# A change to a kernel

A Trainium2 kernel in raw Bass. Each change is traced through the code before it is run; then its result is given, and at the end why.

## The inputs

From the reference program:

~~~python
D_MODEL = 1024
BATCH = 1
SEQ = 512
DEPTH = 1
DEC_BATCH = 1
DEC_SEQ = 1024
PAST_LEN = 128
N_HEADS_ATTN = 8
QK_NOPE_DIM = 64
QK_ROPE_DIM = 32
V_HEAD_DIM = 64
Q_LORA_RANK = 256
KV_LORA_RANK = 128
ROPE_THETA = 10000.0
Q_BLOCK = 128
D_ATTN = N_HEADS_ATTN * V_HEAD_DIM
N_HEADS_SSD = 8
SSD_HEAD_DIM = 64
D_SSD = N_HEADS_SSD * SSD_HEAD_DIM
SSD_GROUPS = 2
D_STATE = 64
D_CONV = 5
CHUNK = 128
CONV_DIM = D_SSD + 2 * SSD_GROUPS * D_STATE
D_MIX = D_ATTN + D_SSD
D_IN_PROJ = Q_LORA_RANK + KV_LORA_RANK + QK_ROPE_DIM + D_SSD + CONV_DIM + 2 * N_HEADS_SSD
N_EXPERTS = 16
CAPACITY_FACTOR = 2
D_EXPERT = 2048
N_MOD = 6
EPS = 1e-6
kernel_name = 'hymba_mla_ssd_ec_moe_encoder'
_drawn_inputs = setup_inputs
def setup_inputs(seed: int = 0) -> dict:
    key = jax.random.key(seed)
    ks = jax.random.split(key, 32)
    f32 = jnp.float32
    nrm = lambda k, shape, sc: jax.random.normal(k, shape, f32) * sc
    gain = lambda k, shape: 1.0 + 0.05 * jax.random.normal(k, shape, f32)
    L = DEPTH
    dt0 = jnp.exp(jax.random.uniform(ks[14], (L, 2, N_HEADS_SSD), f32, math.log(1e-3), math.log(1e-1)))
    return {
        'x_prompt': nrm(ks[0], (BATCH, SEQ, D_MODEL), 1.0),
        'x_sample': nrm(ks[1], (DEC_BATCH, DEC_SEQ, D_MODEL), 1.0),
        'c_prompt': nrm(ks[2], (BATCH, D_MODEL), 1.0),
        'c_sample': nrm(ks[3], (DEC_BATCH, D_MODEL), 1.0),
        'w_ada': nrm(ks[4], (L, D_MODEL, N_MOD * D_MODEL), 0.5 * D_MODEL ** -0.5),
        'b_ada': nrm(ks[5], (L, N_MOD * D_MODEL), 0.01),
        'norm1_w': gain(ks[6], (L, D_MODEL)),
        'w_in': nrm(ks[7], (L, D_MODEL, D_IN_PROJ), D_MODEL ** -0.5),
        'q_norm_w': gain(ks[8], (L, Q_LORA_RANK)),
        'w_uq': nrm(ks[9], (L, Q_LORA_RANK, N_HEADS_ATTN * (QK_NOPE_DIM + QK_ROPE_DIM)), Q_LORA_RANK ** -0.5),
        'kv_norm_w': gain(ks[10], (L, KV_LORA_RANK)),
        'w_ukv': nrm(ks[11], (L, KV_LORA_RANK, N_HEADS_ATTN * (QK_NOPE_DIM + V_HEAD_DIM)), KV_LORA_RANK ** -0.5),
        'attn_norm_w': gain(ks[12], (L, D_ATTN)),
        'conv_w': nrm(ks[13], (L, D_CONV, CONV_DIM), D_CONV ** -0.5),
        'conv_b': nrm(ks[15], (L, CONV_DIM), 0.01),
        'a_log': jnp.log(jax.random.uniform(ks[16], (L, 2, N_HEADS_SSD), f32, 1.0, 16.0)),
        'dt_bias': dt0 + jnp.log(-jnp.expm1(-dt0)),
        'd_skip': gain(ks[17], (L, N_HEADS_SSD)),
        'ssd_norm_w': gain(ks[18], (L, D_SSD)),
        'w_out': nrm(ks[19], (L, D_MIX, D_MODEL), D_MIX ** -0.5),
        'norm2_w': gain(ks[20], (L, D_MODEL)),
        'w_router': nrm(ks[21], (L, D_MODEL, N_EXPERTS), D_MODEL ** -0.5),
        'w_gate': nrm(ks[22], (L, N_EXPERTS, D_MODEL, D_EXPERT), D_MODEL ** -0.5),
        'w_up': nrm(ks[23], (L, N_EXPERTS, D_MODEL, D_EXPERT), D_MODEL ** -0.5),
        'w_down': nrm(ks[24], (L, N_EXPERTS, D_EXPERT, D_MODEL), D_EXPERT ** -0.5),
        'final_norm_w': gain(ks[25], (D_MODEL,)),
    }
def setup_inputs(seed=0):
    import zlib
    import numpy as np
    out = dict(_drawn_inputs(seed))
    spreads = {}
    factors = {'b_ada': 3.719,
     'norm1_w': 3.203,
     'q_norm_w': 8.0,
     'kv_norm_w': 4.241,
     'attn_norm_w': 5.35,
     'conv_b': 8.0,
     'd_skip': 148.817,
     'ssd_norm_w': 4.385,
     'norm2_w': 5.853}
    for name, (base, spread) in spreads.items():
        noise = np.random.default_rng([zlib.crc32(name.encode()), seed]).standard_normal(out[name].shape)
        drawn = base * np.exp(spread * noise) if base else spread * noise
        out[name] = __import__('jax').numpy.asarray(drawn.astype(out[name].dtype))
    for name, factor in factors.items():
        out[name] = (out[name] * factor).astype(out[name].dtype)
    return out
~~~

## The kernel

This version passes the check below. Parts that the changes do not touch are left out, as marked.

~~~python
from contextlib import ExitStack
import concourse.bass as bass
from concourse import mybir
ALU = mybir.AluOpType
ACT = mybir.ActivationFunctionType
AX_X = mybir.AxisListType.X
F32 = mybir.dt.float32
U32 = mybir.dt.uint32
F32R = mybir.dt.float32r
P = 128
D = 1024
KD = D // P
T_OF = (512, 1024)
NT = sum(T_OF) // P
TILES = ((0, 4), (4, 12))
NH, DN, DR, DV = 8, 64, 32, 64
# ... lines 17 to 26 left out
NE, FE = 16, 2048
# ... lines 28 to 33 left out
for _name, _n in (("c", 2 * KD), ("norm1", KD), ("norm2", KD), ("final", KD), ("q_norm", 2), ("kv_norm", 1),
# ... lines 35 to 44 left out
def tile_pipeline(eng, phases):
    least, most = min(ahead for ahead, _ in phases), max(ahead for ahead, _ in phases)
    def alone(t):
        for ahead, step in phases:
            if 0 <= t + ahead < NT:
                step(t + ahead, (t + ahead) % 2, int(t + ahead >= TILES[1][0]))
    lo, hi = (TILES[1][0] - least + 1) // 2, (NT - most) // 2
    for t in range(-most, 2 * lo):
        alone(t)
    with eng.Fori(lo, hi) as i:
        for j in range(2):
            for ahead, step in phases:
                step(i * 2 + (j + ahead), (j + ahead) % 2, 1)
    for t in range(2 * hi, NT - least):
        alone(t)
# ... lines 60 to 80 left out
class Order:
    def __init__(self, eng, sem, base=0):
        self.eng, self.sem, self.base, self.n = eng, sem, base, 0
# ... lines 84 to 87 left out
class Core:
    def __init__(self, nc, ctx, io):
        self.nc, self.ctx, self.io = nc, ctx, io
        self.banks = ctx.enter_context(nc.psum_tensor("banks", [P, 8 * 512], F32))
        self.ps = [self.banks[:, 512 * i:512 * i + 512] for i in range(8)]
        self.masks = self.sbuf("masks", [P, 6, P])
        self.cols = self.sbuf("cols", [P, NCOL])
        self.rows = self.sbuf("rows", [P, NROW])
        self.rope = self.sbuf("rope", [P, 8, 2, 16])
        self.mod = self.sbuf("mod", [P, 6 * KD, 2])
        self.scale1 = self.sbuf("scale1", [P, KD, 2])
        self.scale2 = self.sbuf("scale2", [P, KD, 2])
        self.eps = self.sbuf("eps", [P, 2])
        self.silu_c = self.sbuf("silu_c_cols", [P, KD, 2])
        self.tot = self.sbuf("chunk_decay", [P, NT, 2, 4])
        self.chosen = self.sbuf("chosen", [P, 48], U32)
        self.gates = self.sbuf("gates", [P, 48])
        self.residual, self.normed = self.dram("residual", [NT * P, D]), self.dram("normed", [NT * P, D])
        self.nat = self.dram("latents", [NT, P, NAT])
        self.ssd_in = self.dram("ssd_tiles", [NT, P, RW])
        self.mixed = self.dram("mixed", [NT, P, 8 * P])
        self.sems = {}
        self.ident = self.masks[:, M_ID, :]
    def sbuf(self, name, shape, dtype=F32):
        return self.ctx.enter_context(self.nc.sbuf_tensor(name, shape, dtype))
    def small(self, name, shape, dtype=F32):
        return self.stage.enter_context(self.nc.sbuf_tensor(name, shape, dtype))
    def sem(self, name):
        if name not in self.sems:
            self.sems[name] = self.nc.alloc_semaphore(name)
        return self.sems[name]
    def release(self):
        self.nc.clear_and_free_semaphores(list(self.sems.values()))
        self.nc.all_engine_barrier()
        self.sems = {}
    def col(self, name, k=0):
        a, _ = COLS[name]
        return self.cols[:, a + k:a + k + 1]
    def dram(self, name, shape):
        return self.nc.dram_tensor(name, shape, F32, kind="Internal").ap()
class Arena:
    def __init__(self, tensor, size):
        self.t, self.size = tensor, size
    def at(self, start, *dims):
        n = 1
        for d in dims:
            n *= d
        assert start + n <= self.size, (start, n, self.size)
        v = self.t[:, start:start + n]
        names = ["a", "b", "c", "d"][:len(dims)]
        if len(dims) == 1:
            return v
        return v.rearrange(f"p ({' '.join(names)}) -> p {' '.join(names)}", **dict(zip(names, dims)))
ARENA = 47232
A_NAT = 25984
A_SLAB, A_MODT = 25984, 30080
# ... lines 144 to 150 left out
def mod_columns(nc, core, bank, slab):
    b0, _ = COLS["b_ada"]
    bias = core.cols[:, bass.ds(slab * 4 + b0, 4)].unsqueeze(2).broadcast_to([P, 4, 2])
    return nc.vector.tensor_tensor(core.mod[:, bass.ds(slab * 4, 4), :],
                                   bank[:, 0:P].rearrange("p (q c) -> p q c", q=4)[:, :, 0:2], bias, ALU.add)
def modulated_gain(nc, core, order, name, out, at):
    n0, n1 = COLS[name]
    gain = core.cols[:, n0:n1].unsqueeze(2).broadcast_to([P, KD, 2])
    order.link(nc.vector.tensor_scalar(out[:], core.mod[:, at:at + KD, :], 1.0, None, ALU.add))
    order.link(nc.vector.tensor_tensor(out[:], out[:], gain, ALU.mult))
def load_tile(sp, dst, x_of, g, request, sem):
    return sp.dma_start(dst, x_of[request][0][bass.ds((g - TILES[request][0]) * P, P), :]).then_inc(sem, 16)
# ... lines 163 to 169 left out
FRONT = 15968
def inputs(core, A):
    nc, io, sem = core.nc, core.io, core.sem
    w_hi, w_lo = (core.small(f"w_in_{n}", [P, KD, DIN], F32R) for n in ("high", "low"))
    hT = [core.small(f"h_parts{b}", [P, KD, 2, 256], F32R) for b in range(2)]
    x = [A.at(F_X + D * j, D) for j in range(2)]
    full, junk = A.at(F_FULL, KD, P), A.at(F_FULL, D)
# ... lines 177 to 202 left out
    b_T, b_N, b_Z, b_X, b_S1, b_S2, b_S3 = (core.ps[0], core.ps[1], core.ps[2], core.ps[3:5], core.ps[5], core.ps[6], core.ps[7])
# ... lines 204 to 206 left out
    rows_mm, rows_out, mod_turned, mod_ready = sem("mod_rows_mm"), sem("mod_rows_out"), sem("mod_turned"), sem("mod_ready")
    x_in = [sem(f"x_in{j}") for j in range(2)]
# ... lines 209 to 212 left out
        sem(n) for n in ("xn_turned", "h_full_act", "h_full_dve", "h_high", "h_low"))
# ... lines 214 to 219 left out
        sem(n) for n in ("conv_silu", "b_groups", "x_turned", "cb_mm", "x_nat", "cb_out", "x_weighted", "state_mm", "state_scan"))
# ... lines 221 to 240 left out
    with nc.Block() as block:
        @block.sync
        def _(sp):
            for name, t in (("p_masks", core.masks), ("p_cols", core.cols), ("p_rows", core.rows), ("p_rope", core.rope)):
                sp.dma_start(t[:], io[name]).then_inc(consts_in, 16)
            w_ada = io["w_ada"][0].rearrange("(k p) n -> p k n", p=P)
            w_in = io["w_in"][0].rearrange("(k p) n -> p k n", p=P)
            x_of = (io["x_prompt"], io["x_sample"])
            def load_slab(s):
                if s > 1:
                    sp.wait_ge(rows_mm, s - 1)
# ... lines 252 to 254 left out
            for t in range(2):
                load_tile(sp, x[t], x_of, t, 0, x_in[t])
# ... lines 257 to 263 left out
            sp.wait_ge(rows_mm, 3)
# ... lines 265 to 268 left out
            sp.wait_ge(rows_mm, SLABS)
# ... lines 270 to 336 left out
        def _(act):
# ... lines 338 to 342 left out
            def stats(t):
                if has(t):
                    j = t % 2
                    act.wait_ge(x_in[j], 16 * (t // 2) + 16)
# ... lines 347 to 349 left out
                    nc.scalar.activation(lnv[:, j:j + 1], ss[:, j:j + 1], ACT.Ln, bias=core.eps[:, 0:1],
                                         scale=1.0 / D).then_inc(x_order, 1)
# ... lines 352 to 355 left out
            def shift(t):
# ... lines 357 to 365 left out
            def high(t):
                if has(t):
                    p = t // 2
                    act.wait_ge(sh_act, t + 1)
                    act.wait_ge(sh_dve, t + 1)
                    if p > 1:
                        act.wait_ge(z_mm, 2 * p - 2)
                        act.wait_ge(xbc_mm, 3 * p - 3)
                    nc.scalar.activation(hT[p % 2][:, :, 0, t % 2 * P:t % 2 * P + P], full, ACT.Copy).then_inc(high_done, 1)
            def weight(i):
                ks, src, parts = pieces[i]
# ... lines 377 to 503 left out
        def _(dve):
# ... lines 505 to 514 left out
            def shift(t):
# ... lines 516 to 522 left out
            def low(t):
                if has(t):
                    dve.wait_ge(high_done, t + 1)
                    high = hT[t // 2 % 2][:, :, 0, t % 2 * P:t % 2 * P + P]
                    nc.vector.tensor_tensor(hT[t // 2 % 2][:, :, 1, t % 2 * P:t % 2 * P + P], full, high.bitcast(F32),
                                            ALU.subtract).then_inc(low_done, 1)
            def weight(i):
                dve.wait_ge(w_high, i + 1)
                ks, src, parts = pieces[i]
# ... lines 532 to 675 left out
            for s in range(SLABS):
                dve.wait_ge(rows_mm, s + 1)
# ... lines 678 to 767 left out
        def _(pe):
            def rows_to_columns(s):
                pe.wait_ge(rows_out, s + 1)
                nc.tensor.transpose(core.ps[5 + s % 2][:, 0:P], rows[s % 2], core.ident).then_inc(mod_turned, 1)
# ... lines 772 to 805 left out
            def by_token(t, out, cols):
                high, low = (hT[t // 2 % 2][:, :, part, t % 2 * P:t % 2 * P + P] for part in range(2))
# ... lines 808 to 870 left out
            for s in range(SLABS):
# ... lines 872 to 874 left out
                mod_rows(nc, b_X[s % 2], core.silu_c, slab[s % 2], 0, KD).then_inc(rows_mm, 1)
# ... lines 876 to 918 left out
def keys(core, A, r):
    nc, io, sem = core.nc, core.io, core.sem
# ... lines 921 to 935 left out
    with nc.Block() as block:
        if r == 0:
            @block.sync
            def _(sp):
                sp.wait_ge(sem("nat_out"), 16 * NT)
                latents = core.nat.rearrange("t p c -> p t c")
                for s, (first, end) in enumerate(TILES):
                    if s:
                        sp.dma_start(wukv, io["w_ukv"][0]).then_inc(sem("w_ukv_in"), 16)
                    sp.dma_start(nat[:, first:end], latents[:, first:end, QL:NAT]).then_inc(sem(f"kv_in{s}"), 16)
                sp.dma_start(wuq, io["w_uq"][0].rearrange("(k p) n -> p k n", p=P)).then_inc(sem("w_uq_in"), 16)
        @block.scalar
        def _(act):
            act.preload_act_table_set("natural_log_exp_and_others")
            act.wait_ge(sem(f"kv_in{r}"), 16)
            def stats(g, i, j):
# ... lines 952 to 968 left out
            def take_kT(g, i, j):
                act.wait_ge(k_turned, g + 1)
                nc.scalar.activation(kT[0:DQK, 0:4, bass.ds(i * P, P)],
                                     core.ps[3][0:DQK, :].rearrange("p (h t) -> p h t", h=4), ACT.Copy).then_inc(kT_act, 1)
            request_pipeline(act, r, [(0, take_kT), (1, take_kv), (2, turned_c), (3, stats)])
        @block.vector
        def _(dve):
# ... lines 976 to 980 left out
            def take_kv(g, i, j):
# ... lines 982 to 984 left out
                spread = [t.unsqueeze(1).broadcast_to([P, NH, 16]) for t in rot]
# ... lines 986 to 992 left out
                kv = core.ps[2].rearrange("p (h e) -> p h e", h=4)
# ... lines 994 to 996 left out
            def take_kT(g, i, j):
                dve.wait_ge(k_turned, g + 1)
                nc.vector.tensor_copy(kT[0:DQK, 4:8, bass.ds(i * P, P)],
                                      core.ps[4][0:DQK, :].rearrange("p (h t) -> p h t", h=4)).then_inc(kT_dve, 1)
            request_pipeline(dve, r, [(0, take_kT), (1, take_kv), (3, norm)])
        @block.tensor
        def _(pe):
            pe.wait_ge(sem("w_ukv_in"), 16)
            def turn_c(g, i, j):
                pe.wait_ge(cn_done, g + 1)
                nc.tensor.transpose(core.ps[0][:, 0:P], cn[j][:, QL:], core.ident).then_inc(turned, 1)
            def expand(g, i, j):
                pe.wait_ge(cT_done, g + 1)
                for half in range(2):
                    mm = nc.tensor.matmul(core.ps[1 + half], cT[j][:, 2, :], wukv[:, 512 * half:512 * half + 512],
                                          start=True, stop=True)
                mm.then_inc(kv_mm, 1)
            def turn_k(g, i, j):
                pe.wait_ge(kn_done, g + 1)
                pe.wait_ge(v_done, g + 1)
                for h in range(NH):
                    mm = nc.tensor.transpose(core.ps[3 + h // 4][0:DQK, h % 4 * P:(h % 4 + 1) * P], kn[j][:, h, :],
                                             core.ident)
# ... lines 1020 to 1022 left out
def mixers(core, A, r):
    nc, io, sem = core.nc, core.io, core.sem
# ... lines 1025 to 1028 left out
    half = nkt // 2
    kT = A.at(A_KT, NH, 1024)
    wuq = A.at(A_WUQ, 2, NH * DQK)
    v = A.at(A_V, 8, NH, DV)
    prob = [A.at(A_P + 1024 * b, 1024) for b in range(2)]
    probT = [A.at(A_PT + 1024 * b, 8, P) for b in range(2)]
    qn = [A.at(A_QN + 768 * j, NH, DQK) for j in range(2)]
    qT = [A.at(A_QT + 1024 * j, NH, P) for j in range(2)]
    o = [A.at(A_O + 1024 * j, 2, NH * DV) for j in range(2)]
    oT = A.at(A_OT, NH * DV)
# ... lines 1039 to 1041 left out
    rot = [A.at(A_ROT + P * i, NH, 16) for i in range(4)]
# ... lines 1043 to 1057 left out
    total = core.small(f"att_total{r}", [P, 2, NH])
    inv = core.small(f"att_inv{r}", [P, 2, NH])
# ... lines 1060 to 1062 left out
        sem(n) for n in ("q_rstd", "cq_normed", "cq_turned", "cqT_done", "q_mm", "q_copied", "q_roped", "q_turned", "qT_done"))
    scored, topped, biased, exped, p_turned, pT_act, pT_dve = (
        sem(n) for n in ("scored", "topped", "biased", "exped", "p_turned", "pT_act", "pT_dve"))
    valued, oT_copied, o_back, o_done, o_rstd_done, o_normed, o_turned, o_mixed = (
        sem(n) for n in ("valued", "oT_copied", "o_back", "o_done", "o_rstd", "o_normed", "o_turned", "o_mixed"))
    act_order, o_order, rope_order, inv_done = sem("q_act_order"), sem("att_o_order"), sem("att_rope_order"), sem("att_inv")
    terms_f, terms_b, seg_mm, e_done, m_done, cbm_done, ctz_done, xdt_done, xd_done = (
        sem(n) for n in ("terms_f", "terms_b", "seg_mm", "seg_exp", "m_done", "cbm_done", "c_groups", "xdt_done", "xd_done"))
    off_mm, off_done, diag_mm, y_order, gated, y_sq, s_rstd_done, y_normed, y_turned, y_mixed = (
        sem(n) for n in ("off_mm", "off_done", "diag_mm", "y_order", "y_gated", "y_sumsq", "y_rstd", "y_normed", "y_turned", "y_mixed"))
    pool_turns, dve_turns = sem("mix_pool_turns"), sem("mix_dve_turns")
    b_pT, b_oT, b_x, b_y = core.ps[4:8]
    slab, slab_rows = A.at(A_SLAB, KD, 512), A.at(A_MODT, P)
    slab_in, late_mm, late_out, late_turned, late_done = (
        sem(n) for n in ("late_slab_in", "late_rows_mm", "late_rows_out", "late_turned", "late_cols"))
    w_ada = io["w_ada"][0].rearrange("(k p) n -> p k n", p=P)
# ... lines 1079 to 1089 left out
    def early(g):
        return isinstance(g, int) and g < 2
    def turn_of(g, j):
        return (g - j) * 8
    with nc.Block() as block:
        @block.sync
        def _(sp):
# ... lines 1097 to 1105 left out
            def load_cq(g, j):
                if not (isinstance(g, int) and g < 2):
                    sp.wait_ge(cq_normed, g - 1)
                sp.dma_start(cq[j], core.nat[bass.ds(g, 1), :, 0:QL].rearrange("o p c -> p (o c)")).then_inc(cq_in[j], 16)
            def load_tile(g, j):
# ... lines 1111 to 1116 stand in the diff
                sp.dma_start(core.mixed[bass.ds(g, 1)].rearrange("o p c -> p (o c)"),
                             mix[j].rearrange("p c t -> p (c t)")).then_inc(mix_out[j], 16)
            def load_slab(n):
                if not (isinstance(n, int) and n == 0):
                    sp.wait_ge(late_mm, n)
                sp.dma_start(slab, w_ada[:, :, bass.ds(n * 512 + 2048, 512)]).then_inc(slab_in, 16)
            def first():
                load_cq(lo, 0)
                load_tile(lo, 0)
                load_cq(lo + 1, 1)
                load_tile(lo + 1, 1)
                if r:
                    load_slab(0)
            def body(g, i, j, before, more, further):
                if further:
                    load_cq(g + 2, j)
                if before:
                    if more:
                        load_tile(g + 1, 1 - j)
                    store(g - 1, 1 - j)
# ... lines 1137 to 1145 stand in the diff
            def terms(g, j):
                wait_apart(pool, tile_in[j], turn_of(g, j) + 16, pool_turns)
                wait_apart(pool, seg_mm, g * 4, pool_turns)
                nc.gpsimd.tensor_tensor(r_sum[:, 1], core.masks[:, M_GE, :].unsqueeze(1).broadcast_to([P, NS, P]),
# ... lines 1150 to 1166 left out
        def _(act):
# ... lines 1168 to 1189 left out
            def exps(g, h, j):
                act.wait_ge(biased, g * NH + (h + 1))
# ... lines 1192 to 1197 left out
            def o_stats(g, j):
# ... lines 1199 to 1201 left out
                nc.scalar.activation(o_ln[:, j:j + 1], o_ss[:, j:j + 1], ACT.Ln, bias=core.eps[:, 0:1],
                                     scale=1.0 / (NH * DV)).then_inc(o_order, 1)
# ... lines 1204 to 1233 left out
            def body(g, i, j, before, more, further):
                for h in range(NH):
# ... lines 1236 to 1239 left out
                    act.wait_ge(p_turned, g * 2 * NH + (2 * h + 1))
# ... lines 1241 to 1245 left out
                    if h + 1 < NH:
# ... lines 1247 to 1267 left out
        def _(dve):
            def front(step, g, i, j):
# ... lines 1270 to 1272 left out
                elif step == Q_ROPE:
# ... lines 1274 to 1276 left out
                    cos, sin = (ropes[:, s:s + 1, :].broadcast_to([P, NH, 16]) for s in range(2))
# ... lines 1278 to 1284 left out
            def tops(g, h):
                dve.wait_ge(scored, g * NH + (h + 1))
                nc.vector.tensor_reduce(top[:, h % 2:h % 2 + 1], core.banks[:, h % 2 * 1024:h % 2 * 1024 + keys_n],
                                        AX_X, ALU.max).then_inc(topped, 1)
                dve.wait_ge(topped, g * NH + (h + 1))
# ... lines 1290 to 1360 left out
            def body(g, i, j, before, more, further):
                for h in range(NH):
# ... lines 1363 to 1382 left out
                    dve.wait_ge(p_turned, g * 2 * NH + (2 * h + 2))
# ... lines 1384 to 1409 left out
        def _(pe):
# ... lines 1411 to 1441 left out
            def scores(g, h, j):
# ... lines 1443 to 1447 left out
                mm.then_inc(scored, 1)
            def turn_p(g, h, part):
                if part:
                    pe.wait_ge(pT_act, g * NH + (h + 1))
                else:
                    pe.wait_ge(exped, g * NH + (h + 1))
                    pe.wait_ge(pT_dve, g * NH + h)
# ... lines 1455 to 1459 left out
            def values(g, pair):
                pe.wait_ge(pT_act, g * NH + (2 * pair + 2))
                pe.wait_ge(pT_dve, g * NH + (2 * pair + 2))
# ... lines 1463 to 1479 left out
            def seg(g, p, behind):
# ... lines 1481 to 1484 left out
                elif behind is not None:
# ... lines 1486 to 1508 left out
            def late_turn(n):
                pe.wait_ge(late_out, n + 1)
                nc.tensor.transpose(b_x[:, 2 * P:3 * P], slab_rows, core.ident).then_inc(late_turned, 1)
# ... lines 1512 to 1520 left out
            def turn_y(g):
                pe.wait_ge(y_normed, g + 1)
                for c in range(4):
                    mm = nc.tensor.transpose(b_y[:, c * P:(c + 1) * P], y[:, 0, c * P:(c + 1) * P], core.ident)
# ... lines 1525 to 1533 left out
            def body(g, i, j, before, more, further):
                for h in range(NH):
                    if h + 1 < NH:
# ... lines 1537 to 1580 left out
def attend(core, A):
# ... lines 1582 to 1584 left out
A_WO, A_MT, A_WR = 0, 8192, 10240
A_OX = 10368
A_GROW = A_OX + 9216
A_AFF = A_GROW + 2048
OUT = A_AFF + 1024
def row_of(nc, bank, columns, k, request, ident):
    return nc.tensor.matmul(bank[:, k % 4 * P:(k % 4 + 1) * P], columns.broadcast_to([P, P]), ident,
                            start=True, stop=True)
def output(core, A):
    nc, io, sem = core.nc, core.io, core.sem
    wo, wr = A.at(A_WO, 8, D), A.at(A_WR, KD, NE)
    w_hi, w_lo = (core.small(f"w_out_{n}", [P, 8, D], F32R) for n in ("high", "low"))
    mt = [A.at(A_MT + D * j, 8, P) for j in range(2)]
    mt_parts = [core.small(f"mixed_parts{j}", [P, 2, 8, P], F32R) for j in range(2)]
    x, x2, xn = ([A.at(A_OX + D * (2 * b + j), D) for j in range(2)] for b in range(3))
    hT = [A.at(A_OX + D * (6 + j), KD, P) for j in range(2)]
    junk = A.at(A_OX + 8 * D, D)
    gate_row = A.at(A_GROW, 2, D)
# ... lines 1603 to 1605 left out
    x_in, mt_in = ([sem(f"{n}{j}") for j in range(2)] for n in ("out_x_in", "mixed_in"))
    res_out, normed_out = ([sem(f"{n}{j}") for j in range(2)] for n in ("residual_out", "normed_out"))
    rows_mm, rows_done, proj_mm, gated, x2_done = (
        sem(n) for n in ("gate_rows_mm", "gate_rows", "out_mm", "out_gated", "x2_done"))
    act_order, rstd_done, xn_done, turned, hT_act, hT_dve = (
# ... lines 1611 to 1617 stand in the diff
        return core.col("attn_norm" if k < 4 else "ssd_norm", k % 4)
# ... lines 1619 to 1634 stand in the diff
                sp.wait_ge(xn_done, g + 1)
                sp.dma_start(core.normed[bass.ds(g * P, P), :], xn[j]).then_inc(normed_out[j], 16)
            tile_pipeline(sp, [(0, front), (-1, back)])
            for j in range(2):
                sp.wait_ge(res_out[j], NT // 2 * 16)
                sp.wait_ge(normed_out[j], NT // 2 * 16)
        @block.scalar
        def _(act):
            act.preload_act_table_set("natural_log_exp_and_others")
            def stats(g, j, r):
                act.wait_ge(x2_done, g + 3)
                nc.scalar.activation(junk, x2[j], ACT.Square, accum_out=ss[:, j:j + 1]).then_inc(act_order, 1)
                act.wait_ge(act_order, g * 2 + 1)
                nc.scalar.activation(ln[:, j:j + 1], ss[:, j:j + 1], ACT.Ln, bias=core.eps[:, 0:1],
                                     scale=1.0 / D).then_inc(act_order, 1)
                act.wait_ge(act_order, g * 2 + 2)
                nc.scalar.activation(rstd[:, j:j + 1], ln[:, j:j + 1], ACT.Exp, scale=-0.5).then_inc(rstd_done, 1)
            def shift(g, j, r):
                act.wait_ge(turned, g + 1)
                for k in range(4):
                    ins = nc.scalar.activation(hT[j][:, k, :], core.ps[2][:, k * P:(k + 1) * P], ACT.Identity,
                                               bias=core.mod[:, 3 * KD + k, r:r + 1], scale=core.scale2[:, k, r:r + 1])
                ins.then_inc(hT_act, 1)
            def exp(g, j, r):
                act.wait_ge(topped, g * 2 + 2)
                nc.scalar.activation(soft[j][:, 0], core.ps[4][:, 0:NE], ACT.Exp, bias=top[:, j:j + 1],
                                     accum_out=total[:, j:j + 1]).then_inc(exped, 1)
            def high(g, j, r):
                act.wait_ge(mt_in[j], (g - j) * 8 + 16)
                if not (isinstance(g, int) and g < 2):
# ... lines 1665 to 1681 stand in the diff
                if isinstance(g, int) and g < 2:
                    pass
                else:
                    dve.wait_ge(res_out[j], (g - j) * 8)
                dve.wait_ge(proj_mm, g * 2 + 2)
                for half in range(2):
                    ins = nc.vector.tensor_tensor(x2[j][:, 512 * half:512 * half + 512], core.ps[6 * j + half],
                                                  gate_row[:, r, 512 * half:512 * half + 512], ALU.mult)
                ins.then_inc(gated, 1)
                dve.wait_ge(x_in[j], (g - j) * 8 + 16)
                dve.wait_ge(gated, g + 1)
                nc.vector.tensor_tensor(x2[j], x2[j], x[j], ALU.add).then_inc(x2_done, 1)
            def norm(g, j, r):
                dve.wait_ge(rstd_done, g + 1)
                if isinstance(g, int) and g < 2:
# ... lines 1697 to 1700 left out
            def shift(g, j, r):
                dve.wait_ge(turned, g + 1)
                for k in range(4, KD):
                    ins = nc.vector.tensor_scalar(hT[j][:, k, :], core.ps[3][:, (k - 4) * P:(k - 3) * P],
                                                  core.scale2[:, k, r:r + 1], core.mod[:, 3 * KD + k, r:r + 1],
                                                  ALU.mult, ALU.add)
                ins.then_inc(hT_dve, 1)
            def top_logit(g, j, r):
                dve.wait_ge(logits, g + 1)
                nc.vector.tensor_reduce(inv[:, j:j + 1], core.ps[4][:, 0:NE], AX_X, ALU.max).then_inc(topped, 1)
# ... lines 1711 to 1717 left out
            def affinities(g, j, r):
                dve.wait_ge(aff_turned, g + 1)
                nc.vector.tensor_copy(aff[32 * r:32 * r + NE, bass.ds((g - TILES[r][0]) * P, P)],
                                      core.ps[5][0:NE, 0:P]).then_inc(aff_done, 1)
            def low(g, j, r):
                dve.wait_ge(mt_high, g + 1)
                nc.vector.tensor_tensor(mt_parts[j][:, 1], mt[j], mt_parts[j][:, 0].bitcast(F32), ALU.subtract
                                        ).then_inc(mt_low, 1)
            for k in range(8):
# ... lines 1727 to 1745 stand in the diff
                    if isinstance(g, int) and g + half == 0:
                        pe.wait_ge(w_low, k + 1)
                    high, low = (mt_parts[j][:, part, k, :] for part in range(2))
                    for n, (a, b) in enumerate(((high, w_hi), (high, w_lo), (low, w_hi))):
                        mm = nc.tensor.matmul(core.ps[6 * j + half], a, b[:, k, cols],
                                              start=(k + n == 0), stop=(k == 7 and n == 2))
                mm.then_inc(proj_mm, 1)
            def first_half(g, j, r):
                pe.wait_ge(mt_low, g + 1)
                pe.wait_ge(x2_done, g + 1)
                project(0, g, j)
# ... lines 1757 to 1762 stand in the diff
                                             xn[j][:, k * P:(k + 1) * P], core.ident)
                mm.then_inc(turned, 1)
            def route(g, j, r):
                pe.wait_ge(hT_act, g + 1)
                pe.wait_ge(hT_dve, g + 1)
                for k in range(KD):
                    mm = nc.tensor.matmul(core.ps[4][:, 0:NE], hT[j][:, k, :], wr[:, k, :],
                                          start=(k == 0), stop=(k == KD - 1))
                mm.then_inc(logits, 1)
            def turn_soft(g, j, r):
                pe.wait_ge(soft_done, g + 1)
                nc.tensor.transpose(core.ps[5][0:NE, 0:P], soft[j][:, 1], core.ident).then_inc(aff_turned, 1)
            tile_pipeline(pe, [(0, first_half), (-2, turn_soft), (-1, turn), (0, second_half), (-1, route)])
def choice(core, A):
    nc, sem = core.nc, core.sem
# ... lines 1778 to 1782 left out
    with nc.Block() as block:
        @block.vector
        def _(dve):
# ... lines 1786 to 1796 left out
            nc.vector.tensor_copy(core.chosen[:], core.ps[0][:, 0:48])
            nc.vector.tensor_copy(core.gates[:], core.ps[0][:, 64:112])
        @block.tensor
        def _(pe):
            pe.wait_ge(sem("choice_ready"), 1)
            nc.tensor.transpose(core.ps[0][:, 0:48], place, core.ident[0:48, 0:48])
            nc.tensor.transpose(core.ps[0][:, 64:112], best, core.ident[0:48, 0:48]).then_inc(turned, 1)
# ... lines 1804 to 1810 left out
def experts(core, A):
    nc, io, sem = core.nc, core.io, core.sem
    raw = [core.small(f"slab_{kind}", [P, KD * 512]) for kind in ("gate", "up", "down")]
    w_hi, w_lo = (core.small(f"weights_{n}", [P, NU, 1024], F32R) for n in ("high", "low"))
    xe = [core.small(f"rows{b}", [CAP[r], D]) for b, r in enumerate((1, 0))]
    y = [core.small(f"weighted{b}", [CAP[r], D]) for b, r in enumerate((1, 0))]
    gain = core.small("gain_rows", [P, 2, D])
# ... lines 1818 to 1838 left out
    def is_first(e, n=0):
        return isinstance(e, int) and e <= n
# ... lines 1841 to 1847 left out
    def spare(s, kind):
        return core.ps[2 * (s % 2) + kind][:, 2 * CT:2 * CT + P]
# ... lines 1850 to 1854 left out
    with nc.Block() as block:
        @block.sync
        def _(sp):
            views = (io["w_gate"][0].rearrange("e (k p) n -> p e k n", p=P),
                     io["w_up"][0].rearrange("e (k p) n -> p e k n", p=P),
                     io["w_down"][0].rearrange("e (k p) n -> p e k n", p=P))
            def load(e, fs):
                for kind, half in PAIRS:
# ... lines 1863 to 1865 left out
                    src = views[kind][:, bass.ds(e, 1)] if not isinstance(e, int) else views[kind][:, e:e + 1]
# ... lines 1867 to 1880 left out
        def _(pool):
# ... lines 1882 to 1888 left out
            def scatter(e):
# ... lines 1890 to 1895 left out
                pool.wait_ge(rows_copied, 4 * NE if isinstance(e, int) and e == NE - 1 else e * 4 + 6)
# ... lines 1897 to 2049 left out
        def _(pe):
            def turn_x(e, s):
# ... lines 2052 to 2058 left out
                for kind in range(2):
                    b, parts = turned(s, kind)
                    for k, r, at, c0, c1 in parts:
                        mm = nc.tensor.transpose(spare(s, kind)[:, at:at + c1 - c0], xe[b][:, k * P:(k + 1) * P],
                                                 core.ident[0:CAP[r], 0:CAP[r]])
                mm.then_inc(x_turned, 1)
            def unit(e, n, before, after):
# ... lines 2066 to 2078 left out
                if kind < 2:
                    out = core.ps[2 * (fc % 2) + kind]
# ... lines 2081 to 2084 left out
                else:
                    for b, tokens, w, first in ((0, sample_hi, w_hi, True), (0, sample_lo, w_hi, False),
                                                (0, sample_hi, w_lo, False), (1, prompt_pair, w_hi, True),
                                                (1, prompt_hi, w_lo, False)):
                        rows, last = tokens.stop - tokens.start, w is w_lo
# ... lines 2090 to 2099 left out
            for b, (r, _, _) in enumerate(SPLIT):
                for half in range(2):
                    for k in range(4 * half, 4 * half + 4):
                        mm = row_of(nc, y_banks[b][:, 512 * half:512 * half + 512], core.mod[:, 5 * KD + k, r:r + 1], k, r,
                                    core.ident)
# ... lines 2105 to 2112 left out
def final(core, A):
    nc, io, sem = core.nc, core.io, core.sem
    x = [A.at(D * j, D) for j in range(4)]
    y = [A.at(D * (4 + j), D) for j in range(4)]
    weight, junk = A.at(8 * D, D), A.at(9 * D, D)
    ss, rms, rstd = (core.small(f"final_{n}", [P, 4]) for n in ("ss", "rms", "rstd"))
    x_in, stored = ([sem(f"{n}{j}") for j in range(4)] for n in ("final_in", "final_out"))
    row_mm, row_done, act_order, root, y_done, x_free = (
        sem(n) for n in ("final_row_mm", "final_row", "final_act_order", "final_root", "final_y", "final_free"))
# ... lines 2122 to 2130 left out
    with nc.Block() as block:
        @block.sync
        def _(sp):
            def body(g, j, r):
                sp.wait_ge(x_free, g + 1)
                sp.dma_start(x[j], core.residual[bass.ds(g * P, P), :]).then_inc(x_in[j], 16)
            tiles(sp, body)
        @block.gpsimd
        def _(pool):
            def body(g, j, r):
                pool.wait_ge(y_done, g + 1)
                out = (io["y_prompt"], io["y_sample"])[r][0]
# ... lines 2143 to 2147 left out
        def _(act):
            def body(g, j, r):
                act.wait_ge(x_in[j], (g - j) * 4 + 16)
                nc.scalar.activation(junk, x[j], ACT.Square, accum_out=ss[:, j:j + 1]).then_inc(act_order, 1)
                act.wait_ge(act_order, g + 1)
                nc.scalar.activation(rms[:, j:j + 1], ss[:, j:j + 1], ACT.Sqrt, bias=core.eps[:, 0:1],
                                     scale=1.0 / D).then_inc(root, 1)
            tiles(act, body)
        @block.vector
        def _(dve):
            dve.sem_inc(x_free, 4)
            for half in range(2):
                dve.wait_ge(row_mm, half + 1)
                nc.vector.tensor_copy(weight[:, 512 * half:512 * half + 512], core.ps[half]).then_inc(row_done, 1)
            dve.wait_ge(row_done, 2)
            def body(g, j, r):
                dve.wait_ge(root, g + 1)
                nc.vector.reciprocal(rstd[:, j:j + 1], rms[:, j:j + 1]).then_inc(sem("final_rstd"), 1)
                if not (isinstance(g, int) and g < 4):
# ... lines 2167 to 2172 left out
            tiles(dve, body)
        @block.tensor
        def _(pe):
            for half in range(2):
                for k in range(4 * half, 4 * half + 4):
                    mm = row_of(nc, core.ps[half], core.col("final", k), k, 0, core.ident)
                mm.then_inc(row_mm, 1)
STAGES = [inputs, attend, output, choice, experts, final]
def encoder_layer(nc, io, stages=None):
    with ExitStack() as ctx:
        core = Core(nc, ctx, io)
        stages = list(stages or STAGES)
        while stages:
            with ExitStack() as memory:
                arena = None
                if stages[0] is not experts:
                    size = {inputs: FRONT, output: OUT}.get(stages[0], ARENA)
                    arena = Arena(memory.enter_context(nc.sbuf_tensor("arena_" + stages[0].__name__, [P, size], F32)), size)
                while stages:
                    stage = stages.pop(0)
                    if stage is output:
                        core.release()
                    with ExitStack() as core.stage:
                        stage(core, arena)
                    if stage is inputs or not stages or stages[0] in (output, experts, final):
                        break
        core.release()
_BIG = ["x_prompt", "x_sample", "w_ada", "w_in", "w_uq", "w_ukv", "w_out", "w_router", "w_gate", "w_up", "w_down"]
_OUTS = [("y_prompt", (1, 512, 1024)), ("y_sample", (1, 1024, 1024))]
def packed(inputs):
    import numpy as np
    names = [("c_prompt",), ("c_sample",), ("norm1_w",), ("norm2_w",), ("final_norm_w",), ("q_norm_w",),
             ("kv_norm_w",), ("attn_norm_w",), ("ssd_norm_w",), ("conv_b",), ("conv_w",), ("b_ada",)]
    rows = np.concatenate([np.asarray(inputs[n[0]]).reshape(-1, P) for n in names])
    k, m = np.arange(P)[:, None], np.arange(P)[None, :]
    masks = np.stack([k == m, k <= m, k > m, k >= m, k < m, k < P + m], axis=1).astype(np.float32)
    vec = np.concatenate([np.asarray(inputs[n]).reshape(-1) for n in ("dt_bias", "a_log", "d_skip")])
# ... lines 2210 to 2218 left out
def kernel(**inputs):
# ... lines 2220 to 2223 left out
    arrays = {n: np.ascontiguousarray(inputs[n]) for n in _BIG}
    arrays.update(packed(inputs))
    io = {n: nc.dram_tensor(n, a.shape, mybir.dt.from_np(a.dtype), kind="ExternalInput").ap() for n, a in arrays.items()}
    for name, shape in _OUTS:
        io[name] = nc.dram_tensor(name, shape, F32, kind="ExternalOutput").ap()
    encoder_layer(nc, io)
    r = run_bass_kernel_spmd(nc, [arrays], core_ids=[0])
    return tuple(r.results[0][name] for name, _ in _OUTS)
~~~

## The check

Each version is built for the chip and then run in the instruction-level simulator with its race detector on. The run must end, and the outputs must be finite and agree with the reference within bounds. A version can fail by a data race, a semaphore race, a deadlock, NaN or inf, wrong values, a read of memory that it has not written, or a refusal by the build. The simulator fills memory that was never written with NaN and refuses most reads of bytes that still belong to an earlier tile.

## Change 1, to the kernel above

~~~diff
--- before.py
+++ after.py
@@ -1111,6 +1111,10 @@
                 if not (isinstance(g, int) and g < 2):
                     sp.wait_ge(gated, g - 1)
                 sp.dma_start(tile[j], core.ssd_in[bass.ds(g, 1)].rearrange("o p c -> p (o c)")).then_inc(tile_in[j], 16)
+            def load_w_out():
+                sp.wait_ge(scored, NT * NH)
+                for k in range(8):
+                    sp.dma_start(A.at(A_WO, 8, D)[:, k, :], io["w_out"][0][k * P:(k + 1) * P, :]).then_inc(sem("w_out_in"), 16)
             def store(g, j):
                 sp.wait_ge(y_mixed, g + 1)
                 sp.wait_ge(o_mixed, g + 1)
@@ -1137,9 +1141,13 @@
                 if r and more:
                     load_slab(i + 1)
             def last(g, j):
+                if r:
+                    load_w_out()
                 store(g, j)
                 for b in range(2):
                     sp.wait_ge(mix_out[b], hi // 2 * 16)
+                if r:
+                    sp.wait_ge(sem("w_out_in"), 8 * 16)
             tiles(sp, first, body, last)
         @block.gpsimd
         def _(pool):
@@ -1611,7 +1619,6 @@
         sem(n) for n in ("out_act_order", "out_rstd", "out_xn", "out_turned", "h2T_act", "h2T_dve"))
     logits, topped, exped, inv_done, soft_done, aff_turned, aff_done = (
         sem(n) for n in ("logits", "logit_top", "logit_exp", "logit_inv", "soft_done", "aff_turned", "aff_done"))
-    wo_in = [sem(f"w_out_in{k}") for k in range(8)]
     w_high, w_low, mt_high, mt_low = (sem(n) for n in ("w_out_high", "w_out_low", "mixed_high", "mixed_low"))
     x_of = (io["x_prompt"], io["x_sample"])
     def gain(k):
@@ -1619,16 +1626,15 @@
     with nc.Block() as block:
         @block.sync
         def _(sp):
-            for k in range(8):
-                sp.dma_start(wo[:, k, :], io["w_out"][0][k * P:(k + 1) * P, :]).then_inc(wo_in[k], 16)
-            sp.dma_start(wr, io["w_router"][0].rearrange("(k p) n -> p k n", p=P)).then_inc(sem("w_router_in"), 16)
             def front(g, j, r):
-                sp.wait_ge(x2_done, g + 1)
-                load_tile(sp, x[j], x_of, g, r, x_in[j])
                 if not (isinstance(g, int) and g < 2):
                     sp.wait_ge(mt_low, g - 1)
                 sp.dma_start(mt[j].rearrange("p c t -> p (c t)"), core.mixed[bass.ds(g, 1)].rearrange("o p c -> p (o c)")
                              ).then_inc(mt_in[j], 16)
+                sp.wait_ge(x2_done, g + 1)
+                load_tile(sp, x[j], x_of, g, r, x_in[j])
+                if isinstance(g, int) and g == 0:
+                    sp.dma_start(wr, io["w_router"][0].rearrange("(k p) n -> p k n", p=P)).then_inc(sem("w_router_in"), 16)
             def back(g, j, r):
                 sp.wait_ge(x2_done, g + 3)
                 sp.dma_start(core.residual[bass.ds(g * P, P), :], x2[j]).then_inc(res_out[j], 16)
@@ -1665,17 +1671,17 @@
                     act.wait_ge(proj_mm, g * 2 - 2)
                 nc.scalar.activation(mt_parts[j][:, 0], mt[j], ACT.Copy).then_inc(mt_high, 1)
             for k in range(8):
-                act.wait_ge(wo_in[k], 16)
                 nc.scalar.activation(w_hi[:, k, :], wo[:, k, :], ACT.Copy, scale=gain(k)).then_inc(w_high, 1)
-            tile_pipeline(act, [(-2, exp), (-1, stats), (-1, shift), (1, high)])
+                if k == 2:
+                    high(0, 0, 0)
+            def next_high(g, j, r):
+                if not (isinstance(g, int) and g == 0):
+                    high(g, j, r)
+            tile_pipeline(act, [(-2, exp), (-1, stats), (-1, shift), (1, next_high)])
         @block.vector
         def _(dve):
             dve.sem_inc(x2_done, 2)
             nc.vector.memset(aff[0:48, :], -1.0)
-            for r in range(2):
-                for half in range(2):
-                    dve.wait_ge(rows_mm, 2 * r + half + 1)
-                    nc.vector.tensor_copy(gate_row[:, r, 512 * half:512 * half + 512], core.ps[half]).then_inc(rows_done, 1)
             def residual(g, j, r):
                 if isinstance(g, int) and g == 0:
                     dve.wait_ge(rows_done, 4)
@@ -1727,19 +1733,25 @@
                 dve.wait_ge(w_high, k + 1)
                 nc.vector.scalar_tensor_tensor(out=w_lo[:, k, :], in0=wo[:, k, :], scalar=gain(k), in1=w_hi[:, k, :].bitcast(F32),
                                                op0=ALU.mult, op1=ALU.subtract).then_inc(w_low, 1)
+                if k == 2:
+                    low(0, 0, 0)
+            for r in range(2):
+                for half in range(2):
+                    dve.wait_ge(rows_mm, 2 * r + half + 1)
+                    nc.vector.tensor_copy(gate_row[:, r, 512 * half:512 * half + 512], core.ps[2 + 2 * r + half]
+                                          ).then_inc(rows_done, 1)
+            def next_low(g, j, r):
+                if not (isinstance(g, int) and g == 0):
+                    low(g, j, r)
             tile_pipeline(dve, [(-2, top_logit), (-1, residual), (-2, softmax), (-1, norm), (-1, shift),
-                                (-2, affinities), (1, low)])
+                                (-2, affinities), (1, next_low)])
         @block.tensor
         def _(pe):
             for r in range(2):
                 for half in range(2):
-                    if r:
-                        pe.wait_ge(rows_done, half + 1)
                     for k in range(4 * half, 4 * half + 4):
-                        mm = row_of(nc, core.ps[half], core.mod[:, 2 * KD + k, r:r + 1], k, r, core.ident)
+                        mm = row_of(nc, core.ps[2 + 2 * r + half], core.mod[:, 2 * KD + k, r:r + 1], k, r, core.ident)
                     mm.then_inc(rows_mm, 1)
-            pe.wait_ge(sem("w_router_in"), 16)
-            pe.wait_ge(rows_done, 4)
             def project(half, g, j):
                 cols = slice(512 * half, 512 * half + 512)
                 for k in range(8):
@@ -1757,6 +1769,9 @@
             def second_half(g, j, r):
                 project(1, g, j)
             def turn(g, j, r):
+                if isinstance(g, int) and g == 0:
+                    pe.wait_ge(rows_done, 4)
+                    pe.wait_ge(sem("w_router_in"), 16)
                 pe.wait_ge(xn_done, g + 1)
                 for k in range(KD):
                     mm = nc.tensor.transpose(core.ps[2 + k // 4][:, k % 4 * P:(k % 4 + 1) * P],
~~~

### Trace

1. The hunks, in order.
 - `mixers`, SP: `load_w_out` waits on `scored`, then issues 8 DMAs into floats 0..8191 of the arena, semaphore `w_out_in`.
 - `mixers`, SP `last`: for r = 1 it calls `load_w_out` before the store and waits for 128 after it.
 - `output`: the eight `wo_in` semaphores go.
 - `output`, SP: the w_out loads go; `front` loads `mt` before `x`; `wr` is loaded after tile 0's `x`.
 - ACT: the `wo_in` waits go; `high(0)` runs after k = 2, and `next_high` skips tile 0.
 - DVE: the gate row copies move behind the weights and read banks 2..5; `low(0)` runs after k = 2, and `next_low` skips tile 0.
 - PE: the gate rows go to banks 2..5 without a wait between requests; the waits on `rows_done` 4 and `w_router_in` move into `turn(0)`.

2. Does the count in `sp.wait_ge(scored, NT * NH)` stand for the last score? NT = 12 and NH = 8, so it waits for 96. `mm.then_inc(scored, 1)` fires once per head, and readers use `g * NH + (h + 1)` with a global g. Tile 11, head 7 gives 96, in the second request, where the load is made. Matmuls complete in program order, so every earlier score matmul has finished reading its operands.

3. Which live data lies in floats 0..8191? `kT = A.at(A_KT, NH, 1024)` is exactly 8192 floats. It is written by `take_kT` in `keys` and needed by the scores. The value of `A_KT` and the rest of the layout are among left-out lines. If kT starts at 0, step 2 covers every reader of the overwritten bytes. The printed lines show no other buffer there, and the wait chosen is the one that frees kT.

4. Can SP's wait in `last` block something that must come before score 96? Before `last`, `body` has issued `load_cq(g + 2)`, `load_tile(g + 1)`, `store(g - 1)` and the slab loads. The final tile's input loads are issued in the preceding bodies. What `last` still holds is the final tile's own store, which reads finished `mix[j]`; no score of the same tile needs it. The previous store, of tile 10, is in the body of tile 11. No cycle appears.

5. Is a partial count of `w_out_in` ever used? Eight DMAs add 16 each, 128 in total, and the only wait is `8 * 16`, on SP. The Trainium skill's DMA page warns that intermediate counts prove nothing when transfers share a semaphore. The full total is the only value consumed here, so all rows have landed.

6. Do the bytes reach `output` under the new name? `attend` uses `arena_attend` of 47232 floats, and `output` uses `arena_output` of `OUT` = 10368 + 9216 + 2048 + 1024 = 22656. Both are the first allocation after the persistent core tensors, in a fresh `ExitStack`, so with the context-managed allocation both start at the same place. The new small tensors follow the 22656-float arena and do not cover its first 8192. No printed line writes 0..8191 in `output`: `mt` starts at 8192, `wr` at 10240, `x` at 10368, and `gate_row` at 19584.

7. Is that write ordered before the ACT and DVE reads of `wo`? SP's wait of 128 is inside the mixers block, and `core.release()` runs `all_engine_barrier()` before `output`. The removed `wo_in` waits are replaced by this chain. `w_out_in` is cleared after its last wait and not used again.

8. ACT by hand: w_high 1, 2, 3, then `high(0, 0, 0)` waits `mt_in[0]` ≥ 16, then w_high 4..8. SP's first DMA is now tile 0's `mt` with no wait ahead of it, so 16 arrives. In `tile_pipeline`, most = 1 and the first trip is t = -1, where `next_high(0)` is skipped; t = 0 does `high(1)`, making mt_high 2. With least = -2, lo = 3 and hi = 5, so the loop's tiles start at 7 and are not integers; `next_high` passes them on. The count stays g + 1.

9. DVE by hand: k = 0..2 needs w_high 1..3; `low(0)` needs mt_high 1, which ACT gives before w_high 4. Then k = 3..7. mt_low is 1 after tile 0, 2 after `low(1)` at t = 0. No wait runs backwards: ACT does not wait on DVE anywhere in this prologue.

10. PE by hand: rows_mm 1..4 into banks 2, 3, 4 and 5. `first_half(0)` waits mt_low 1 and w_low k + 1, using bank 0. `second_half(0)` uses bank 1, and tile 1 uses banks 6 and 7. Could DVE's row copies collide with these? The copies read banks 2..5 after rows_mm 1..4, each after the last matmul into that bank. The Trainium skill's PSUM page makes same bank and quadrant the collision condition; these banks differ. Each row matmul has `start=True` on disjoint columns and accumulates nothing, so the cleared bits cost nothing.

11. Next use of banks 2..5: `turn(0)` at t = 1 writes banks 2 and 3 after `rows_done` 4. `route(0)` in bank 4 and `turn_soft(0)` in bank 5 come later on PE. DVE reaches those copies after its weights, needing only ACT and rows_mm; the projection of tile 0 does not need rows_done. `residual(0)` waits rows_done 4 and proj_mm 2, both obtainable.

12. SP in `front`: g = 0 and g = 1 pass x2_done 1 and 2 through `sem_inc(x2_done, 2)`. At g = 2, mt_low ≥ 1 means `low(0)` finished, and it followed mt_high 1, so both readers of `mt[0]` are done. Then x2_done ≥ 3 means `residual(0)` has read `x[0]`. At g = 7: mt_low ≥ 6, x2_done ≥ 8, both tile 5 done. Could `mt` before `x` starve? `low(g - 2)` needs its earlier `mt` and work issued before it, not the `x` of tile g. At g = 11 the requirement is mt_low 10, x2_done 12, given by tile 9.

13. `wr`: loaded after tile 0's `x`; the only printed reader is `route`, and `turn(0)` waits 16 before `route(0)` on the same engine. The wait precedes the first read.

14. Weighing: no count, bank or order fails. The riskiest access is the early write of w_out over the attention arena, closed by `sp.wait_ge(scored, NT * NH)` if `A_KT` is 0, and carried to `output` by the 128 wait and the barrier. The unseen layout leaves a small chance of a race there. The forecast is a pass.

Verdict before the run: it passes the check (chance of passing: 84 in 100).

### Result

The version read memory that it had not written, or went out of bounds.

~~~text
RuntimeError: Attempt to read data for sbuf tensor arena_output (id: 61) accessed memory that's potentially conflicting with
  - arena_attend (line 2205, 
~~~

## Why change 1 failed

Another version passed the same check. Against the failing version:

~~~diff
--- before.py
+++ after.py
@@ -126,14 +126,18 @@
     def dram(self, name, shape):
         return self.nc.dram_tensor(name, shape, F32, kind="Internal").ap()
 class Arena:
-    def __init__(self, tensor, size):
-        self.t, self.size = tensor, size
+    def __init__(self, *parts):
+        self.parts = parts
     def at(self, start, *dims):
         n = 1
         for d in dims:
             n *= d
-        assert start + n <= self.size, (start, n, self.size)
-        v = self.t[:, start:start + n]
+        for t, size in self.parts:
+            if start < size:
+                break
+            start -= size
+        assert start + n <= size, (start, n, size)
+        v = t[:, start:start + n]
         names = ["a", "b", "c", "d"][:len(dims)]
         if len(dims) == 1:
             return v
@@ -2192,25 +2196,25 @@
                 for k in range(4 * half, 4 * half + 4):
                     mm = row_of(nc, core.ps[half], core.col("final", k), k, 0, core.ident)
                 mm.then_inc(row_mm, 1)
-STAGES = [inputs, attend, output, choice, experts, final]
-def encoder_layer(nc, io, stages=None):
+SHARED = 8192
+def encoder_layer(nc, io):
     with ExitStack() as ctx:
         core = Core(nc, ctx, io)
-        stages = list(stages or STAGES)
-        while stages:
+        def run(stages, *sizes):
             with ExitStack() as memory:
-                arena = None
-                if stages[0] is not experts:
-                    size = {inputs: FRONT, output: OUT}.get(stages[0], ARENA)
-                    arena = Arena(memory.enter_context(nc.sbuf_tensor("arena_" + stages[0].__name__, [P, size], F32)), size)
-                while stages:
-                    stage = stages.pop(0)
-                    if stage is output:
-                        core.release()
+                parts = [(memory.enter_context(nc.sbuf_tensor(f"arena_{stages[0].__name__}", [P, size], F32)), size)
+                         if isinstance(size, int) else (size, SHARED) for size in sizes]
+                for stage in stages:
                     with ExitStack() as core.stage:
-                        stage(core, arena)
-                    if stage is inputs or not stages or stages[0] in (output, experts, final):
-                        break
+                        stage(core, Arena(*parts))
+        run([inputs], FRONT)
+        with ExitStack() as both:
+            shared = both.enter_context(nc.sbuf_tensor("keys_or_w_out", [P, SHARED], F32))
+            run([attend], shared, ARENA - SHARED)
+            core.release()
+            run([output, choice], shared, OUT - SHARED)
+        run([experts])
+        run([final], ARENA)
         core.release()
 _BIG = ["x_prompt", "x_sample", "w_ada", "w_in", "w_uq", "w_ukv", "w_out", "w_router", "w_gate", "w_up", "w_down"]
 _OUTS = [("y_prompt", (1, 512, 1024)), ("y_sample", (1, 1024, 1024))]
~~~

`load_w_out` writes w_out through `A.at(A_WO, 8, D)` while `A` is the attention arena, whose tensor is `arena_attend`. In `output` the same expression, `wo, wr = A.at(A_WO, 8, D), ...`, views a different tensor, `arena_output`, allocated by `encoder_layer` in a fresh `ExitStack` after `arena_attend` was freed. The change removed every write of `wo` in `output`. The first reads are ACT's `nc.scalar.activation(w_hi[:, k, :], wo[:, k, :], ...)`, likely the access reported. Those bytes still belong to `arena_attend`, and the simulator refuses most reads of bytes that belong to an earlier tensor. The rule comes from the check's text and the message.

The repair allocates `keys_or_w_out` once, outside both `run` calls, and `Arena(*parts)` maps offsets 0..8191 to it in both stages. Writer and reader then name one live tensor, and their shared address no longer rests on two allocations coinciding. That cures the ownership fault.

On a chip the harm is not shown. If both arenas start at the same address, the bytes are w_out, landed by the wait for `8 * 16` and followed by the barrier in `core.release()`. Equal start addresses are probable from the allocation order, and the message names `arena_attend` as the conflict, but no address is printed. Not run.

The trace in hindsight. Step 6 went wrong. It asked "Do the bytes reach `output` under the new name?" and answered only with addresses: "so with the context-managed allocation both start at the same place". It named both `arena_attend` and `arena_output`, yet assumed that equal addresses make the data readable. The check states that the simulator "refuses most reads of bytes that still belong to an earlier tile". The line `memory.enter_context(nc.sbuf_tensor("arena_" + stages[0].__name__, ...))`, with the break at `stages[0] in (output, experts, final)`, shows two tensors, and no remaining line in `output` writes 0..8191 of the second. Step 14 inherited this and ranked the overwrite of kT as the riskiest access instead of the handover.

Step 8 is right: lo = 3 and hi = 5, so in the loop `next_high` takes tiles 7 to 10, and tile 11 comes in the tail as an integer. The count stays g + 1.

To carry over. When a load is moved ahead of a stage boundary, check that the writer and the later reader use the same allocated tensor, not just the same offset or address: this simulator tracks ownership of bytes by tensor.
